# A change to a kernel

A Trainium2 kernel in Tile for eight cores. Each change is traced through the code before it is run; then its result is given, and at the end why.

## The inputs

From the reference program:

~~~python
D_MODEL = 2048
BATCH = 1
SEQ = 256
DEPTH = 2
SSD_HEADS = 32
SSD_HEAD_DIM = 64
SSD_WIDTH = SSD_HEADS * SSD_HEAD_DIM
SSD_STATE = 128
SSD_GROUPS = 4
SSD_CONV = 4
SSD_CHUNK = 128
SSD_CONV_DIM = SSD_WIDTH + 2 * SSD_GROUPS * SSD_STATE
DT_MIN = 0.001
DT_MAX = 0.1
SB_HEADS = 16
SB_HEAD_DIM = 128
SB_WIDTH = SB_HEADS * SB_HEAD_DIM
SB_BLOCK = 128
IN_DIM = SSD_WIDTH + SSD_CONV_DIM + SSD_HEADS + 3 * SB_WIDTH
MIX_WIDTH = SSD_WIDTH + SB_WIDTH
POOL_WINDOWS = (2, 4, 8, 16)
POOL_GROUP = D_MODEL // len(POOL_WINDOWS)
D_FF = 4 * D_MODEL
EPS = 1e-6
kernel_name = 'hybrid_ssd_stickbreak_pool_trunk'
_drawn_inputs = setup_float32
def setup_float32(seed: int = 0) -> dict:
    key = jax.random.key(0)
    ks = jax.random.split(key, 20)
    ne = (DEPTH + 1) // 2
    no = DEPTH // 2
    f32 = jnp.float32
    def normal(k, shape, s):
        return jax.random.normal(k, shape, f32) * s
    def gain(k, shape):
        return 1.0 + 0.02 * jax.random.normal(k, shape, f32)
    dt0 = jnp.exp(jax.random.uniform(ks[5], (ne, SSD_HEADS), f32, math.log(DT_MIN), math.log(DT_MAX)))
    return {
        'x': normal(ks[0], (BATCH, SEQ, D_MODEL), 1.0),
        'hyb_norm': gain(ks[1], (ne, D_MODEL)),
        'hyb_w_in': normal(ks[2], (ne, D_MODEL, IN_DIM), D_MODEL ** -0.5),
        'ssd_conv_w': normal(ks[3], (ne, SSD_CONV, SSD_CONV_DIM), SSD_CONV ** -0.5),
        'ssd_conv_b': normal(ks[4], (ne, SSD_CONV_DIM), 0.02),
        'ssd_dt_bias': dt0 + jnp.log(-jnp.expm1(-dt0)),
        'ssd_a_log': jnp.log(jax.random.uniform(ks[6], (ne, SSD_HEADS), f32, 1.0, 16.0)),
        'ssd_d': 1.0 + 0.1 * jax.random.normal(ks[7], (ne, SSD_HEADS), f32),
        'ssd_out_norm': gain(ks[8], (ne, SSD_WIDTH)),
        'sb_q_norm': gain(ks[9], (ne, SB_HEAD_DIM)),
        'sb_k_norm': gain(ks[10], (ne, SB_HEAD_DIM)),
        'hyb_w_out': normal(ks[11], (ne, MIX_WIDTH, D_MODEL), MIX_WIDTH ** -0.5),
        'pool_norm': gain(ks[12], (no, D_MODEL)),
        'pool_w': normal(ks[13], (no, len(POOL_WINDOWS), POOL_GROUP, POOL_GROUP), POOL_GROUP ** -0.5),
        'pool_b': normal(ks[14], (no, D_MODEL), 0.02),
        'pool_scale': gain(ks[15], (no, D_MODEL)),
        'mlp_norm': gain(ks[16], (DEPTH, D_MODEL)),
        'mlp_w_up': normal(ks[17], (DEPTH, D_MODEL, D_FF), D_MODEL ** -0.5),
        'mlp_w_down': normal(ks[18], (DEPTH, D_FF, D_MODEL), D_FF ** -0.5),
    }
def setup_float32(seed=0):
    import zlib
    import numpy as np
    out = dict(_drawn_inputs(seed))
    spreads = {}
    factors = {'ssd_conv_b': 3.349,
     'ssd_out_norm': 4.717,
     'sb_q_norm': 8.0,
     'sb_k_norm': 21.883,
     'pool_norm': 19.87,
     'pool_b': 15.188,
     'pool_scale': 17.9,
     'mlp_norm': 2.772}
    for name, (base, spread) in spreads.items():
        noise = np.random.default_rng([zlib.crc32(name.encode()), seed]).standard_normal(out[name].shape)
        drawn = base * np.exp(spread * noise) if base else spread * noise
        out[name] = __import__('jax').numpy.asarray(drawn.astype(out[name].dtype))
    for name, factor in factors.items():
        out[name] = (out[name] * factor).astype(out[name].dtype)
    return out
def setup_inputs():
    return {k: jnp.asarray(v).astype(jnp.bfloat16) for k, v in setup_float32(0).items()}
~~~

## The kernel

This version passes the check below.

~~~python
import ml_dtypes
import numpy as np
from concourse import bass, mybir
from concourse.replica_groups import get_hbm_peer
ALL = ("core_a", "core_b", "hbm")
GR = [list(range(8))]
BF = mybir.dt.bfloat16
F32 = mybir.dt.float32
ACT = mybir.ActivationFunctionType
OP = mybir.AluOpType
EPS = 1e-6
SYNC = mybir.DependencyInfo(mybir.DependencyClass.Sync, mybir.DependencyReason.DATA)
D = 2048
def input_shard_spec():
    return {
        "mlp_norm": (None, ALL),
        "pool_norm": (None, ALL),
        "pool_b": (None, ALL),
        "pool_scale": (None, ALL),
        "ssd_out_norm": (None, ALL),
        "ssd_dt_bias": (None, ALL),
        "ssd_a_log": (None, ALL),
        "ssd_d": (None, ALL),
        "pool_w": (None, ("core_a", "core_b"), None, "hbm"),
        "mlp_w_up": (None, None, ALL),
    }
def const_tables():
    i = np.arange(128)
    ident = np.eye(128)
    uinc = (i[:, None] <= i[None, :]) * 1.0
    ustr = (i[:, None] < i[None, :]) * 1.0
    lstr = (i[:, None] > i[None, :]) * 1.0
    ones = np.ones((128, 128))
    neg = -1e30 * (i[:, None] >= i[None, :])
    c = np.concatenate([ident, uinc, ones, uinc, neg, lstr], axis=1)
    pool = np.zeros((4, 128, 3, 128))
    for g, win in enumerate((2, 4, 8, 16)):
        t, tp = i[:, None], i[None, :]
        band = (t <= tp) & (t > tp - win)
        pool[g, :, 0, :] = band / np.minimum(tp + 1, win) - ident
        pool[g, :, 1, :] = band / win - ident
        pool[g, :, 2, :] = ((t - 128) > tp - win) / win
    b = ml_dtypes.bfloat16
    return c.astype(b), pool.reshape(4, 128, 384).astype(b)
def kernel(tc, ins, outs):
    nc = tc.nc
    V, S, G, T = nc.vector, nc.scalar, nc.gpsimd, nc.tensor
    cst_np, pool_np = const_tables()
    cst_d = nc.inline_tensor(cst_np, name="cst_tab")
    pool_d = nc.inline_tensor(pool_np, name="pool_tab")
    import contextlib
    with contextlib.ExitStack() as es:
        wp = es.enter_context(tc.tile_pool(name="wp", bufs=1))
        cp = es.enter_context(tc.tile_pool(name="cp", bufs=1))
        tp = es.enter_context(tc.tile_pool(name="tp", bufs=2))
        mx_es = contextlib.ExitStack()
        mp = mx_es.enter_context(tc.tile_pool(name="mp", bufs=1))
        mt = mx_es.enter_context(tc.tile_pool(name="mt", bufs=2))
        ps_dn = es.enter_context(tc.psum_pool(name="ps_dn", bufs=4))
        ps_up = es.enter_context(tc.psum_pool(name="ps_up", bufs=2))
        ps_ms = es.enter_context(tc.psum_pool(name="ps_ms", bufs=2))
        S.preload_act_table_set("natural_log_exp_and_others")
        def mc(name, shape, dt):
            return mp.tile(shape, dt, name=name)
        def ct(name, shape, dt):
            return cp.tile(shape, dt, name=name)
        es.enter_context(tc.manual_schedule())
        x = ins["x"]
        w_in = ins["hyb_w_in"]
        cst = ct("cst", [128, 768], BF)
        rows_h = mc("rows_h", [16, 128], BF)
        rows_c = mc("rows_c", [15, 128], BF)
        rows_s = mc("rows_s", [10, 128], BF)
        sml = mc("sml", [128, 12], BF)
        xt = [tp.tile([128, D], BF, name="allx_m") for h in range(2)]
        for q in range(2):
            for h in range(2):
                nc.sync.dma_start(
                    out=xt[h][:, q * 1024 : q * 1024 + 1024], in_=x[0, h * 128 : (h + 1) * 128, q * 1024 : q * 1024 + 1024]
                )
        nc.scalar.dma_start(out=cst[:, 0:128], in_=cst_d[:, 0:128])
        nc.scalar.dma_start(out=rows_h[:], in_=ins["hyb_norm"][0, :].rearrange("(a b) -> a b", b=128))
        ident, uinc, ones = cst[:, 0:128], cst[:, 128:256], cst[:, 256:384]
        mask3 = cst[:, 128:512]
        neg, lstr = cst[:, 512:640], cst[:, 640:768]
        sp = nc.sync.partition_id()
        ap_ = nc.scalar.partition_id()
        gp = nc.gpsimd.partition_id()
        vp = V.partition_id()
        par = V.snap(vp % 2)
        hist = []
        def wload(out, in_, flight=4, after=None):
            d = nc.sync.dma_start(out=out, in_=in_)
            if after is not None:
                tc.add_manual_dep(d.ins, after.ins.name, SYNC, reason="exchange first")
            if len(hist) >= flight:
                tc.add_manual_dep(d.ins, hist[-flight].ins.name, SYNC, reason="few in flight")
            hist.append(d)
        def wcols(start, n):
            return w_in[0, :, bass.ds(start, n)].rearrange("(k p) c -> p k c", p=128)
        w_xbc = wp.tile([128, 16, 512], BF, name="w_xbc")
        w_vz = wp.tile([128, 16, 512], BF, name="w_vz")
        w_v, w_z = w_vz[:, :, 0:256], w_vz[:, :, 256:512]
        w_bc, w_dt = w_xbc[:, :, 256:384], w_xbc[:, :, 384:388]
        w_qk = wp.tile([128, 16, 512], BF, name="w_qk")
        def load_in(dst, start, n):
            src = wcols(start, n)
            for k in range(0, 16, 4):
                wload(dst[:, k : k + 4, :], src[:, k : k + 4, :], 4)
        def load_bc(dst, start, n):
            src = wcols(start, n)
            for k in range(0, 16, 8):
                wload(dst[:, k : k + 8, :], src[:, k : k + 8, :], 4)
        load_in(w_xbc[:, :, 0:256], sp * 256 + 2048, 256)
        load_bc(w_bc, (sp // 2) * 128 + (sp % 2) * 512 + 4096, 128)
        wload(w_dt, wcols(sp * 4 + 5120, 4), 4)
        load_in(w_qk[:, :, 0:256], sp * 256 + 5152, 256)
        load_in(w_z, sp * 256, 256)
        load_in(w_qk[:, :, 256:512], sp * 256 + 7200, 256)
        load_in(w_v, sp * 256 + 9248, 256)
        cw, cb = ins["ssd_conv_w"], ins["ssd_conv_b"]
        rows2 = lambda ap: ap.rearrange("(a b) -> a b", b=128)
        abc = (ap_ // 2) * 128 + (ap_ % 2) * 512 + 2048
        gbc = (gp // 2) * 128 + (gp % 2) * 512 + 2048
        nc.scalar.dma_start(out=rows_c[0:4, :], in_=cw[0, :, bass.ds(ap_ * 256, 128)])
        nc.scalar.dma_start(out=rows_c[4:8, :], in_=cw[0, :, bass.ds(ap_ * 256 + 128, 128)])
        nc.scalar.dma_start(out=rows_c[8:12, :], in_=cw[0, :, bass.ds(abc, 128)])
        nc.gpsimd.dma_start(out=rows_c[12:14, :], in_=rows2(cb[0, bass.ds(gp * 256, 256)]))
        nc.gpsimd.dma_start(out=rows_c[14:15, :], in_=rows2(cb[0, bass.ds(gbc, 128)]))
        nc.scalar.dma_start(out=cst[:, 128:768], in_=cst_d[:, 128:768])
        nc.gpsimd.dma_start(out=sml[:, 0:4], in_=ins["ssd_dt_bias"][0, :].partition_broadcast(128))
        nc.gpsimd.dma_start(out=sml[:, 4:8], in_=ins["ssd_a_log"][0, :].partition_broadcast(128))
        nc.gpsimd.dma_start(out=sml[:, 8:12], in_=ins["ssd_d"][0, :].partition_broadcast(128))
        for r, n, ap in (
            (0, 2, ins["ssd_out_norm"][0, :]), (2, 1, ins["sb_q_norm"][0, :]), (3, 1, ins["sb_k_norm"][0, :]),
            (4, 2, ins["mlp_norm"][0, :]), (6, 2, ins["mlp_norm"][1, :]), (8, 2, ins["pool_norm"][0, :]),
        ):
            nc.gpsimd.dma_start(out=rows_s[r : r + n, :], in_=rows2(ap))
        ones_f = mc("ones_f", [128, 128], F32)
        V.memset(ones_f[:], 1.0)
        w_up, w_dn = [[None] * 2, [None] * 2], [None] * 2
        pending = []
        def load_up(layer, q, pool, name):
            src = ins["mlp_w_up"][layer].rearrange("(k p) c -> p k c", p=128)
            def piece(k, **kw):
                if k == 0:
                    w_up[layer][q] = pool.tile([128, 16, 512], BF, name=name)
                wload(w_up[layer][q][:, k : k + 2, :], src[:, k : k + 2, q * 512 : q * 512 + 512], **kw)
            pending.extend((piece, k) for k in range(0, 16, 2))
        def load_dn0(q, pool, name):
            src = ins["mlp_w_down"][0, bass.ds(sp * 1024 + q * 512, 512), :].rearrange("(k p) c -> p k c", p=128)
            def piece(kn, **kw):
                n, k = kn // 4, kn % 4
                if kn == 0:
                    w_dn[q] = pool.tile([128, 4, D], BF, name=name)
                wload(w_dn[q][:, k, n * 1024 : n * 1024 + 1024], src[:, k, n * 1024 : n * 1024 + 1024], **kw)
            pending.extend((piece, k) for k in range(8))
        def release(n, after=None, flight=3):
            for _ in range(min(n, len(pending))):
                fn, k = pending.pop(0)
                fn(k, after=after, flight=flight)
        w_out = wp.tile([128, 32, 256], BF, name="w_out")
        wo = ins["hyb_w_out"][0, :, bass.ds(sp * 256, 256)].rearrange("(k p) c -> p k c", p=128)
        for k in range(0, 32, 4):
            wload(w_out[:, k : k + 4, :], wo[:, k : k + 4, :])
        xo = ct("xo", [128, 2, 256], BF)
        wload(xo[:], x[0, :, bass.ds(sp * 256, 256)].rearrange("(h p) c -> p h c", p=128))
        load_up(0, 0, wp, "w_up0a")
        load_up(0, 1, wp, "w_up0b")
        release(6, flight=4)
        def inv_sqrt(out, in_):
            S.activation(out=out, in_=in_, func=ACT.Ln)
            S.activation(out=out, in_=out, func=ACT.Exp, scale=-0.5)
        def gather(dst, src, pat="R p f -> S p R f"):
            with tc.collective(replica_groups=GR, shared_outs=[dst], sems=1) as cc:
                (r,) = cc.sems
                inc = cc.remote_dma_broadcast_einops(dst, src, remote_sem=r, repeat=pat)
                cc.wait_inc(r, inc, acquire=[dst])
        def gathers(pairs):
            with tc.collective(replica_groups=GR, shared_outs=[d for d, _ in pairs], sems=len(pairs)) as cc:
                incs = [
                    cc.remote_dma_broadcast_einops(d, s_, remote_sem=r, repeat="R p f -> S p R f")
                    for (d, s_), r in zip(pairs, cc.sems)
                ]
                for (d, _), r, inc in zip(pairs, cc.sems, incs):
                    cc.wait_inc(r, inc, acquire=[d])
        class Block:
            def __init__(self, pairs, extra=0):
                self.pairs = [list(p) for p in pairs]
                self.es = contextlib.ExitStack()
                self.cc = self.es.enter_context(
                    tc.collective(replica_groups=GR, shared_outs=[p[0] for p in pairs], sems=len(pairs) + extra)
                )
                self.sems = list(self.cc.sems)
                self.incs = [None] * len(pairs)
            def send_free(self, i, j, src):
                self.incs[i] = self.cc.remote_dma_broadcast_einops(
                    self.pairs[i][0], src, remote_sem=self.sems[i], repeat="R p f -> S p R f", local_sem=self.sems[j]
                )
            def settle(self, j, src):
                self.cc.wait_inc(
                    self.sems[j], nc.gpsimd.remote_dma_broadcast_local_sem_inc, acquire_for_writing=[src],
                    block_collective=True,
                )
            def send(self, i, src=None, **pattern):
                dst, s0 = self.pairs[i]
                pattern = pattern or {"repeat": "R p f -> S p R f"}
                self.incs[i] = self.cc.remote_dma_broadcast_einops(
                    dst, s0 if src is None else src, remote_sem=self.sems[i], **pattern
                )
            def sibling(self, i, src, j=None):
                own = {} if j is None else {"local_sem": self.sems[j]}
                for arm in tc.SwitchCoreId([mybir.EngineType.Pool], n=128):
                    peer = get_hbm_peer(arm.pa)
                    self.cc.remote_dma(
                        self.pairs[i][0], src, remote_sem=self.sems[i], pid=peer.peer_pid,
                        routing_id=peer.peer_routing_id, dma_engine_mask=peer.peer_dma_mask, **own,
                    )
                    if own:
                        self.cc.wait_inc(
                            self.sems[j], peer.peer_dma_mask.bit_count(), acquire_for_writing=[src], block_collective=True
                        )
                    self.incs[i] = peer.peer_dma_mask.bit_count()
            def exchange(self, i, src):
                self.send(i, src, rearrange="R p S f -> S p R f")
            def wait(self, i):
                self.cc.wait_inc(self.sems[i], self.incs[i], acquire=[self.pairs[i][0]])
            def close(self):
                self.es.close()
        junk = ct("junk", [128, 256], BF)
        junk2 = tp.tile([128, 8, 256], BF, name="po")
        ss4 = mc("ss4", [128, 2, 2], F32)
        g_ps = ps_ms.tile([128, 16], BF, name="ms")
        T.transpose(g_ps[:], rows_h[:], ident[0:16, 0:16])
        g_h = mc("g_h", [128, 16], F32)
        V.tensor_copy(g_h[:], g_ps[:])
        hT = mc("hT", [128, 16, 256], BF)
        eps_c = mc("eps_c", [128, 1], F32)
        V.memset(eps_c[:], EPS)
        xp = mc("xp", [128, 3, 260], BF)
        V.memset(xp[:, :, 0:4], 0.0)
        def xpose(q, h, n_dve):
            tr = ps_dn.tile([128, 8, 128], BF, name="dn")
            for j in range(8):
                k = q * 8 + j
                T.transpose(tr[:, j, :], xt[h][:, k * 128 : (k + 1) * 128], ident)
            V.tensor_tensor(
                out=hT[:, q * 8 : q * 8 + n_dve, h * 128 : (h + 1) * 128], in0=tr[:, 0:n_dve, :],
                in1=g_h[:, q * 8 : q * 8 + n_dve].unsqueeze(2).to_broadcast([128, n_dve, 128]), op=OP.mult,
            )
            for j in range(n_dve, 8):
                S.activation(
                    out=hT[:, q * 8 + j, h * 128 : (h + 1) * 128], in_=tr[:, j, :], func=ACT.Copy,
                    scale=g_h[:, q * 8 + j : q * 8 + j + 1],
                )
        for q in range(2):
            for h in range(2):
                S.activation(
                    out=junk2[:, 0:4, :].rearrange("p a b -> p (a b)"), in_=xt[h][:, q * 1024 : q * 1024 + 1024],
                    func=ACT.Square, accum_out=ss4[:, q, h : h + 1],
                )
        xpose(0, 0, 8)
        xpose(0, 1, 8)
        xpose(1, 0, 8)
        xpose(1, 1, 5)
        def proj_t(ps, w, ks=range(16)):
            for k in ks:
                T.matmul(ps, lhsT=w[:, k, :], rhs=hT[:, k, :], start=(k == 0), stop=(k == 15))
        def proj(ps, w, h, ks=range(16)):
            for k in ks:
                T.matmul(ps, lhsT=hT[:, k, h * 128 : h * 128 + 128], rhs=w[:, k, :], start=(k == 0), stop=(k == 15))
        px = [ps_up.tile([128, 256], F32, name="up") for _ in range(2)]
        w_x = [w_xbc[:, :, 0:128], w_xbc[:, :, 128:256]]
        proj_t(px[0][:], w_x[0], range(8))
        proj_t(px[1][:], w_x[1], range(8))
        rx = mc("rx", [128, 2], F32)
        V.tensor_tensor(out=rx[:], in0=ss4[:, 0, :], in1=ss4[:, 1, :], op=OP.add)
        V.tensor_scalar(out=rx[:], in0=rx[:], scalar1=1.0 / D, scalar2=EPS, op0=OP.mult, op1=OP.add)
        inv_sqrt(rx[:], rx[:])
        def row_bcast(dst_ps, col):
            for h in range(2):
                df = mt.tile([128, 128], F32, name="dg_f")
                V.tensor_scalar(out=df[:], in0=ident, scalar1=col[:, h : h + 1], scalar2=None, op0=OP.mult)
                T.matmul(dst_ps[:, h * 128 : (h + 1) * 128], lhsT=ones_f[:], rhs=df[:], start=True, stop=True)
        vr_ps = ps_ms.tile([128, 15], BF, name="ms")
        T.transpose(vr_ps[:], rows_c[:], ident[0:15, 0:15])
        vcc = mc("vcc", [128, 15], F32)
        V.tensor_copy(vcc[:], vr_ps[:])
        dgc = tp.tile([128, 12, 128], BF, name="rv")
        def conv_diag(b):
            for j in range(4 * b, 4 * b + 4):
                V.tensor_scalar(out=dgc[:, j, :], in0=ident, scalar1=vcc[:, j : j + 1], scalar2=None, op0=OP.mult)
        conv_diag(0)
        for b in range(2):
            proj_t(px[b][:], w_x[b], range(8, 16))
        rxb_ps = ps_ms.tile([128, 256], F32, name="ms")
        row_bcast(rxb_ps, rx)
        rxb = mc("rxb", [128, 256], F32)
        S.copy(rxb[:], rxb_ps[:])
        conv_diag(1)
        V.tensor_tensor(out=xp[:, 0, 4:260], in0=px[0][:], in1=rxb[:], op=OP.mult)
        V.tensor_tensor(out=xp[:, 1, 4:260], in0=px[1][:], in1=rxb[:], op=OP.mult)
        conv_diag(2)
        def conv(ps, b):
            for tap in range(4):
                T.matmul(
                    ps, lhsT=dgc[:, 4 * b + tap, :], rhs=xp[:, b, 1 + tap : 257 + tap], start=(tap == 0), stop=(tap == 3)
                )
        def sig_act(out, in_):
            S.activation(out=out, in_=in_, func=ACT.Exp, scale=-1.0)
            S.activation(out=out, in_=out, func=ACT.Ln, bias=1.0)
            S.activation(out=out, in_=out, func=ACT.Exp, scale=-1.0)
        pbc = ps_ms.tile([128, 256], F32, name="ms")
        proj_t(pbc[:], w_bc)
        xh = mc("xh", [128, 2, 256], F32)
        pxc = []
        for b in range(2):
            pxc.append(ps_dn.tile([128, 256], F32, name="dn"))
            conv(pxc[b][:], b)
        V.tensor_tensor(out=xp[:, 2, 4:260], in0=pbc[:], in1=rxb[:], op=OP.mult)
        for b in range(2):
            V.tensor_scalar(
                out=xh[:, b, :], in0=pxc[b][:], scalar1=vcc[:, 12 + b : 13 + b], scalar2=-80.0, op0=OP.add, op1=OP.max
            )
        xe = mc("xe", [128, 2, 256], F32)
        sig_act(xe[:], xh[:])
        dps = ps_ms.tile([128, 2, 4], F32, name="ms")
        for h in range(2):
            proj(dps[:, h, :], w_dt, h)
        pbc_c = ps_dn.tile([128, 256], F32, name="dn")
        conv(pbc_c[:], 2)
        smf = mc("smf", [128, 12], F32)
        V.tensor_copy(smf[:], sml[:])
        nega = mc("nega", [128, 4], F32)
        S.activation(out=nega[:], in_=smf[:, 4:8], func=ACT.Exp)
        dtr = mc("dtr", [128, 2, 4], F32)
        for h in range(2):
            V.scalar_tensor_tensor(
                out=dtr[:, h, :], in0=dps[:, h, :], scalar=rx[:, h : h + 1], in1=smf[:, 0:4], op0=OP.mult, op1=OP.add
            )
        dta = mc("dta", [128, 2, 4], F32)
        dt = mc("dt", [128, 2, 4], F32)
        da = mc("da", [128, 2, 4], F32)
        S.activation(out=dta[:], in_=dtr[:], func=ACT.Abs)
        S.activation(out=dta[:], in_=dta[:], func=ACT.Exp, scale=-1.0)
        S.activation(out=dta[:], in_=dta[:], func=ACT.Ln, bias=1.0)
        bh = mc("bh", [128, 256], F32)
        V.tensor_scalar(out=bh[:], in0=pbc_c[:], scalar1=vcc[:, 14:15], scalar2=-80.0, op0=OP.add, op1=OP.max)
        be = mc("be", [128, 256], F32)
        sig_act(be[:], bh[:])
        xc = mc("xc", [128, 2, 256], BF)
        V.tensor_tensor(out=xc[:], in0=xe[:], in1=xh[:], op=OP.mult)
        def up_tile():
            return ps_up.tile([128, 256], F32, name="up")
        qkT = mc("qkT", [128, 2, 2, 256], BF)
        def qk_a(ps):
            t = mt.tile([128, 256], F32, name="qk_t")
            V.tensor_tensor(out=t[:], in0=ps, in1=rxb[:], op=OP.mult)
            sq = mt.tile([128, 256], BF, name="qk_sq")
            S.activation(out=sq[:], in_=t[:], func=ACT.Square)
            return t, sq
        def qk_b(sq):
            sp_ = ps_ms.tile([128, 256], F32, name="ms")
            T.matmul(sp_[:], lhsT=ones, rhs=sq[:], start=True, stop=True)
            r = mt.tile([128, 256], F32, name="qk_r")
            S.activation(out=r[:], in_=sp_[:], func=ACT.Ln, scale=1.0 / 128, bias=eps_c[:])
            S.activation(out=r[:], in_=r[:], func=ACT.Exp, scale=-0.5)
            return r
        def qk_c(t, r, i, a):
            V.scalar_tensor_tensor(
                out=qkT[:, i, a, :], in0=t[:], scalar=qn[:, i : i + 1], in1=r[:], op0=OP.mult, op1=OP.mult
            )
        E = mc("E", [128, 3, 512], BF)
        Lh = mc("Lh", [128, 2, 4, 128], BF)
        Dh = mc("Dh", [128, 4, 128], BF)
        def seg(i, sb, lb):
            sg = ps_dn.tile([128, 4, 128], F32, name="dn")
            for h in range(4):
                if sb == lb:
                    T.matmul(sg[:, h, :], lhsT=Lh[:, sb, h, :], rhs=uinc, start=True, stop=True)
                else:
                    T.matmul(sg[:, h, :], lhsT=Lh[:, 0, h, :], rhs=ones, start=True, stop=False)
                    T.matmul(sg[:, h, :], lhsT=Dh[:, h, :], rhs=uinc, start=False, stop=True)
            S.activation(out=E[:, i, :], in_=sg[:].rearrange("p a b -> p (a b)"), func=ACT.Exp)
        pq = [None] * 2
        pq[0] = up_tile()
        proj_t(pq[0][:], w_qk[:, :, 0:128])
        V.scalar_tensor_tensor(out=dt[:], in0=dtr[:], scalar=0.0, in1=dta[:], op0=OP.max, op1=OP.add)
        V.scalar_tensor_tensor(
            out=da[:], in0=dt[:], scalar=-1.0, in1=nega[:].unsqueeze(1).to_broadcast([128, 2, 4]), op0=OP.mult, op1=OP.mult
        )
        for h in range(4):
            V.tensor_scalar(out=Lh[:, 0, h, :], in0=lstr, scalar1=da[:, 0, h : h + 1], scalar2=None, op0=OP.mult)
        tq0, sq0 = qk_a(pq[0][:])
        pq[1] = up_tile()
        proj_t(pq[1][:], w_qk[:, :, 128:256], range(8))
        xtp = ps_dn.tile([128, 2, 2, 128], BF, name="dn")
        for c in range(2):
            for b in range(2):
                T.transpose(xtp[:, c, b, :], xc[:, b, c * 128 : c * 128 + 128], ident)
        proj_t(pq[1][:], w_qk[:, :, 128:256], range(8, 16))
        bcs = mc("bcs", [128, 256], BF)
        V.tensor_tensor(out=bcs[:], in0=be[:], in1=bh[:], op=OP.mult)
        gsa = [tp.tile([128, 8, 258], BF, name="allx_m") for _ in range(2)]
        bsib = mc("bsib", [128, 256], BF)
        am = [tp.tile([128, 8, 256], BF, name="po") for h in range(2)]
        al1 = [tp.tile([128, 8, 258], BF, name="rv") for h in range(2)]
        bb = Block(
            [(bsib[:], None)] + [(gsa[h][:].bitcast(F32), None) for h in range(2)] + [(am[h][:], None) for h in range(2)]
            + [(al1[h][:].bitcast(F32), None) for h in range(2)]
        )
        bb.sibling(0, bcs[:])
        bb.wait(0)
        seg(0, 0, 0)
        rq0 = qk_b(sq0)
        for h in range(4):
            V.tensor_scalar(out=Dh[:, h, :], in0=ones, scalar1=da[:, 1, h : h + 1], scalar2=None, op0=OP.mult)
        tq1, sq1 = qk_a(pq[1][:])
        vr2_ps = ps_ms.tile([128, 10], BF, name="ms")
        T.transpose(vr2_ps[:], rows_s[:], ident[0:10, 0:10])
        vc = ct("vc", [128, 10], F32)
        V.tensor_copy(vc[:], vr2_ps[:])
        qn = mc("qn", [128, 2], F32)
        V.tensor_scalar(out=qn[:, 0:1], in0=vc[:, 2:3], scalar1=128 ** -0.5, scalar2=None, op0=OP.mult)
        V.tensor_copy(qn[:, 1:2], vc[:, 3:4])
        pz = [None] * 2
        pz[0] = up_tile()
        proj_t(pz[0][:], w_z[:, :, 0:128], range(8))
        seg(1, 0, 1)
        for h in range(4):
            V.tensor_scalar(out=Lh[:, 1, h, :], in0=lstr, scalar1=da[:, 1, h : h + 1], scalar2=None, op0=OP.mult)
        qk_c(tq0, rq0, 0, 0)
        rq1 = qk_b(sq1)
        xdt = mc("xdt", [128, 2, 256], BF)
        for c in range(2):
            V.tensor_tensor(
                out=xdt[:, c, :].rearrange("p (a b) -> p a b", a=4),
                in0=xtp[:, c, :, :].rearrange("p a (q b) -> p (a q) b", q=2),
                in1=dt[:, c, :].unsqueeze(2).to_broadcast([128, 4, 64]), op=OP.mult,
            )
        proj_t(pz[0][:], w_z[:, :, 0:128], range(8, 16))
        zr = [mc(f"zr{b}", [128, 256], F32) for b in range(2)]
        ze = [mc(f"ze{b}", [128, 256], F32) for b in range(2)]
        def gate_z(b):
            V.tensor_tensor(out=zr[b][:], in0=pz[b][:], in1=rxb[:], op=OP.mult)
            V.tensor_scalar(out=zr[b][:], in0=zr[b][:], scalar1=-80.0, scalar2=None, op0=OP.max)
            sig_act(ze[b][:], zr[b][:])
        seg(2, 1, 1)
        bc = mc("bc", [128, 2, 256], BF)
        V.tensor_copy(bc[:, bass.ds(par, 1), :], bcs[:].unsqueeze(1))
        V.tensor_copy(bc[:, bass.ds(1 - par, 1), :], bsib[:].unsqueeze(1))
        gate_z(0)
        qk_c(tq1, rq1, 0, 1)
        pz[1] = up_tile()
        proj_t(pz[1][:], w_z[:, :, 128:256], range(8))
        cbp = ps_dn.tile([128, 3, 128], F32, name="dn")
        T.matmul(cbp[:, 0:2, :].rearrange("p a b -> p (a b)"), lhsT=bc[:, 0, 0:128], rhs=bc[:, 1, :], start=True, stop=True)
        T.matmul(cbp[:, 2, :], lhsT=bc[:, 0, 128:256], rhs=bc[:, 1, 128:256], start=True, stop=True)
        cbm = mc("cbm", [128, 3, 128], BF)
        V.tensor_tensor(
            out=cbm[:].rearrange("p a b -> p (a b)"), in0=cbp[:].rearrange("p a b -> p (a b)"), in1=mask3, op=OP.mult
        )
        W = mc("W", [128, 3, 4, 128], BF)
        for i in range(3):
            V.tensor_tensor(
                out=W[:, i, :, :], in0=E[:, i, :].rearrange("p (a b) -> p a b", a=4),
                in1=cbm[:, i, :].unsqueeze(1).to_broadcast([128, 4, 128]), op=OP.mult,
            )
        proj_t(pz[1][:], w_z[:, :, 128:256], range(8, 16))
        gate_z(1)
        dcol = mc("dcol", [128, 2], F32)
        for b in range(2):
            for q in range(2):
                V.tensor_copy(
                    dcol[q * 64 : q * 64 + 64, b : b + 1], smf[q * 64 : q * 64 + 64, 8 + 2 * b + q : 9 + 2 * b + q]
                )
        pk = [None] * 2
        pk[0] = up_tile()
        proj_t(pk[0][:], w_qk[:, :, 256:384], range(8))
        yp = [ps_dn.tile([128, 256], F32, name="dn") for _ in range(2)]
        y1 = [mc(f"y1_{b}", [128, 256], F32) for b in range(2)]
        gsq = mc("gsq", [128, 2, 256], BF)
        for b in range(2):
            for h in range(2 * b, 2 * b + 2):
                q = (h % 2) * 64
                hs = slice(h * 64, h * 64 + 64)
                T.matmul(yp[b][q : q + 64, 0:128], lhsT=xdt[:, 0, hs], rhs=W[:, 0, h, :], start=True, stop=True)
                T.matmul(yp[b][q : q + 64, 128:256], lhsT=xdt[:, 0, hs], rhs=W[:, 1, h, :], start=True, stop=False)
                T.matmul(yp[b][q : q + 64, 128:256], lhsT=xdt[:, 1, hs], rhs=W[:, 2, h, :], start=False, stop=True)
            V.scalar_tensor_tensor(
                out=y1[b][:], in0=xc[:, b, :], scalar=dcol[:, b : b + 1], in1=yp[b][:], op0=OP.mult, op1=OP.add
            )
            V.tensor_tensor(out=y1[b][:], in0=y1[b][:], in1=zr[b][:], op=OP.mult)
        proj_t(pk[0][:], w_qk[:, :, 256:384], range(8, 16))
        tk0, sk0 = qk_a(pk[0][:])
        gx = mc("gx", [128, 2, 258], BF)
        for b in range(2):
            V.tensor_tensor(out=y1[b][:], in0=y1[b][:], in1=ze[b][:], op=OP.mult)
            S.activation(out=gsq[:, b, :], in_=y1[b][:], func=ACT.Square)
        pk[1] = up_tile()
        proj_t(pk[1][:], w_qk[:, :, 384:512], range(8))
        proj_t(pk[1][:], w_qk[:, :, 384:512], range(8, 16))
        rk0 = qk_b(sk0)
        gss_ps = ps_ms.tile([128, 2], F32, name="ms")
        for c in range(2):
            for b in range(2):
                T.matmul(
                    gss_ps[:, c : c + 1], lhsT=gsq[:, b, c * 128 : c * 128 + 128], rhs=ones[:, 0:1],
                    start=(b == 0), stop=(b == 1),
                )
        tk1, sk1 = qk_a(pk[1][:])
        qk_c(tk0, rk0, 1, 0)
        for b in range(2):
            V.tensor_scalar(
                out=gx[:, :, b * 128 : b * 128 + 128], in0=y1[b][:].rearrange("p (h t) -> p h t", h=2),
                scalar1=vc[:, b : b + 1], scalar2=None, op0=OP.mult,
            )
        for h in range(2):
            V.tensor_copy(gx[:, h, 256:258].bitcast(F32), gss_ps[:, h : h + 1])
        for h in range(2):
            bb.send(1 + h, gx[:, h, :].bitcast(F32))
        release(3, after=bb.cc.last_trigger, flight=4)
        for h in range(2):
            bb.wait(1 + h)
        def scores(cols, blocks):
            zp = ps_dn.tile([128, cols], F32, name="dn")
            for c, kb, qb, diag in blocks:
                for a in range(2):
                    o = zp[:, c + a * 128 : c + a * 128 + 128]
                    T.matmul(
                        o, lhsT=qkT[:, 1, a, kb * 128 : kb * 128 + 128], rhs=qkT[:, 0, a, qb * 128 : qb * 128 + 128],
                        start=True, stop=not diag,
                    )
                    if diag:
                        T.matmul(o, lhsT=ident, rhs=neg, start=False, stop=True)
            return zp
        def softplus_act(zp, cols):
            l = mt.tile([128, cols], F32, name=f"sp_l{cols}", bufs=1)
            S.activation(out=l[:], in_=zp[:], func=ACT.Abs)
            S.activation(out=l[:], in_=l[:], func=ACT.Exp, scale=-1.0)
            S.activation(out=l[:], in_=l[:], func=ACT.Ln, bias=1.0)
            return l
        def softplus_s(zp, l, cols):
            s = mt.tile([128, cols], BF, name=f"sp_s{cols}", bufs=1)
            V.scalar_tensor_tensor(out=s[:], in0=zp[:], scalar=0.0, in1=l[:], op0=OP.max, op1=OP.add)
            return s
        def softplus_l(zp, l):
            V.scalar_tensor_tensor(out=l[:], in0=zp[:], scalar=0.0, in1=l[:], op0=OP.min, op1=OP.subtract)
        def weights(l, bt, cols):
            V.tensor_sub(l[:], l[:], bt[:])
            w = mt.tile([128, cols], BF, name=f"sp_w{cols}", bufs=1)
            S.activation(out=w[:], in_=l[:], func=ACT.Exp)
            return w
        vb = mc("vb", [128, 2, 256], BF)
        pv = [None] * 2
        pv[0] = up_tile()
        proj(pv[0][:], w_v, 0, range(8))
        rk1 = qk_b(sk1)
        proj(pv[0][:], w_v, 0, range(8, 16))
        qk_c(tk1, rk1, 1, 1)
        S.activation(out=vb[:, 0, :], in_=pv[0][:], func=ACT.Copy, scale=rx[:, 0:1])
        pv[1] = up_tile()
        proj(pv[1][:], w_v, 1, range(4))
        zA = scores(256, [(0, 0, 0, True)])
        zB = scores(512, [(0, 0, 1, False), (256, 1, 1, True)])
        lA = softplus_act(zA, 256)
        lB = softplus_act(zB, 512)
        proj(pv[1][:], w_v, 1, range(4, 16))
        sA = softplus_s(zA, lA, 256)
        softplus_l(zA, lA)
        btA = ps_ms.tile([128, 256], F32, name="ms")
        T.matmul(btA[:], lhsT=lstr, rhs=sA[:], start=True, stop=True)
        wA = weights(lA, btA, 256)
        V.tensor_scalar(out=vb[:, 1, :], in0=pv[1][:], scalar1=rx[:, 1:2], scalar2=None, op0=OP.mult)
        sB = softplus_s(zB, lB, 512)
        softplus_l(zB, lB)
        sout = [None] * 2
        def out_ssd(h, groups):
            sout[h] = sout[h] or [ps_dn.tile([128, 2, 256], F32, name="dn") for _ in range(2)]
            for g in groups:
                for k in range(4 * g, 4 * g + 4):
                    T.matmul(
                        sout[h][g // 2][:, g % 2, :],
                        lhsT=gsa[h][:, k // 2, (k % 2) * 128 : (k % 2) * 128 + 128],
                        rhs=w_out[:, k, :], start=(k % 4 == 0), stop=(k % 4 == 3),
                    )
        def out_acc(h):
            acc[h] = ct(f"x1_{h}", [128, 256], F32)
            for g in range(4):
                V.scalar_tensor_tensor(
                    out=acc[h][:], in0=sout[h][g // 2][:, g % 2, :], scalar=gr[:, g, h : h + 1],
                    in1=acc[h][:] if g else xo[:, h, :], op0=OP.mult, op1=OP.add,
                )
        acc = [None] * 2
        mA = [ct(f"mA{h}", [128, 256], BF) for h in range(2)]
        out_ssd(0, range(3))
        avA = ps_ms.tile([128, 256], F32, name="ms")
        for a in range(2):
            T.matmul(
                avA[:, a * 128 : a * 128 + 128], lhsT=vb[:, 0, a * 128 : a * 128 + 128], rhs=wA[:, a * 128 : a * 128 + 128],
                start=True, stop=True,
            )
        S.copy(mA[0][:], avA[:])
        bb.send(3, mA[0][:])
        bb.wait(3)
        release(2, after=bb.cc.last_trigger, flight=4)
        btB = ps_ms.tile([128, 512], F32, name="ms")
        T.matmul(btB[:, 0:256], lhsT=lstr, rhs=sB[:, 0:256], start=True, stop=False)
        T.matmul(btB[:, 0:256], lhsT=ones, rhs=sB[:, 256:512], start=False, stop=True)
        T.matmul(btB[:, 256:512], lhsT=lstr, rhs=sB[:, 256:512], start=True, stop=True)
        wB = weights(lB, btB, 512)
        gr = ct("gr", [128, 4, 2], F32)
        for h in range(2):
            gs = gsa[h][:, :, 256:258].bitcast(F32).rearrange("p (g c) o -> p g (c o)", c=2)
            V.tensor_tensor(out=gr[:, :, h], in0=gs[:, :, 0], in1=gs[:, :, 1], op=OP.add)
        V.tensor_scalar(out=gr[:], in0=gr[:], scalar1=1.0 / 512, scalar2=EPS, op0=OP.mult, op1=OP.add)
        inv_sqrt(gr[:], gr[:])
        out_ssd(0, range(3, 4))
        out_ssd(1, range(2))
        avB = ps_ms.tile([128, 256], F32, name="ms")
        for a in range(2):
            o, vs = avB[:, a * 128 : a * 128 + 128], slice(a * 128, a * 128 + 128)
            T.matmul(o, lhsT=vb[:, 0, vs], rhs=wB[:, vs], start=True, stop=False)
            T.matmul(o, lhsT=vb[:, 1, vs], rhs=wB[:, 256 + a * 128 : 384 + a * 128], start=False, stop=True)
        S.copy(mA[1][:], avB[:])
        bb.send(4, mA[1][:])
        bb.wait(4)
        release(1, after=bb.cc.last_trigger, flight=4)
        out_acc(0)
        def out_attn(h):
            ps = ps_up.tile([128, 256], F32, name="up")
            for k in range(16):
                T.matmul(
                    ps[:], lhsT=am[h][:, k // 2, (k % 2) * 128 : (k % 2) * 128 + 128], rhs=w_out[:, 16 + k, :],
                    start=(k == 0), stop=(k == 15),
                )
            return ps
        def evac(banks):
            po = tp.tile([128, 8, 256], BF, name="po")
            pof = po[:].rearrange("p a b -> p (a b)")
            for n in range(4):
                o = pof[:, n * 512 : n * 512 + 512]
                if n % 2 == 0:
                    V.tensor_copy(o, banks[n][:])
                else:
                    S.copy(o, banks[n][:])
            return po
        def fold(rv):
            for n in (4, 2, 1):
                V.tensor_tensor(out=rv[:, 0:n, :], in0=rv[:, 0:n, :], in1=rv[:, n : 2 * n, :], op=OP.add)
            return rv[:, 0, :]
        def prep_norm(tag, h, xb, gcol):
            tr = ps_ms.tile([128, 2, 128], BF, name="ms")
            for j in range(2):
                T.transpose(tr[:, j, :], xb[:, j * 128 : j * 128 + 128], ident)
            xg = ct(f"xg_{tag}{h}", [128, 258], BF)
            S.activation(out=junk[:, 0:256], in_=xb[:], func=ACT.Square, accum_out=xg[:, 256:258].bitcast(F32))
            V.tensor_tensor(
                out=xg[:, 0:256].rearrange("p (a b) -> p a b", a=2), in0=tr[:],
                in1=vc[:, gcol : gcol + 2].unsqueeze(2).to_broadcast([128, 2, 128]), op=OP.mult,
            )
            return xg
        def send_x2(h, blk, i):
            tr = ps_ms.tile([128, 2, 128], BF, name="ms")
            for j in range(2):
                T.transpose(tr[:, j, :], x2b[h][:, j * 128 : j * 128 + 128], ident)
            ssp = ct(f"ssp{h}", [128, 1], F32)
            S.activation(out=junk[:, 0:256], in_=x2b[h][:], func=ACT.Square, accum_out=ssp[:])
            xgp[h] = ct(f"xg_p{h}", [128, 256], BF)
            V.tensor_tensor(
                out=xgp[h][:].rearrange("p (a b) -> p a b", a=2), in0=tr[:],
                in1=vc[:, 8:10].unsqueeze(2).to_broadcast([128, 2, 128]), op=OP.mult,
            )
            blk.send_free(i + 1, 11 + h, ssp[:])
            blk.sibling(i, xgp[h][:], 13 + h)
            blk.settle(11 + h, ssp[:])
        xgp = [None] * 2
        def mean_sq(tag, h, allx):
            tot = ct(f"tot_{tag}{h}", [128, 1], F32)
            V.reduce_sum(out=tot[:], in_=allx[:, :, 256:258].bitcast(F32).rearrange("p a b -> p (a b)"), axis=mybir.AxisListType.X)
            V.tensor_scalar(out=tot[:], in0=tot[:], scalar1=1.0 / D, scalar2=EPS, op0=OP.mult, op1=OP.add)
            return tot
        def up_blocks(layer, allx, u, f0, nf, hook):
            pu = ps_up.tile([128, nf, 128], F32, name="up")
            for f in range(f0, f0 + nf):
                hook(f)
                for k in range(16):
                    mm = T.matmul(
                        pu[:, f - f0, :], lhsT=w_up[layer][f // 4][:, k, (f % 4) * 128 : (f % 4) * 128 + 128],
                        rhs=allx[:, k // 2, (k % 2) * 128 : (k % 2) * 128 + 128], start=(k == 0), stop=(k == 15),
                    )
            hook(("e", f0))
            r = tp.tile([128, 4, 128], BF, name="r")
            S.activation(out=r[:, 0:nf, :], in_=pu[:], func=ACT.Relu)
            V.tensor_tensor(out=u[:, f0 : f0 + nf, :], in0=r[:, 0:nf, :], in1=r[:, 0:nf, :], op=OP.mult)
        def hooked(hooks):
            def hook(i):
                for fn in hooks.get(i, ()):
                    fn()
            return hook
        def down0(banks, u, g, hook):
            for n in range(4):
                hook(g * 4 + n)
                for k in range(g * 4, g * 4 + 4):
                    T.matmul(
                        banks[n][:], lhsT=u[:, k, :], rhs=w_dn[g][:, k % 4, n * 512 : n * 512 + 512],
                        start=(k == 0), stop=(k == 7),
                    )
        def u_tile():
            return tp.tile([128, 8, 128], BF, name="u")
        def dn_banks():
            return [ps_dn.tile([128, 512], F32, name="dn") for _ in range(4)]
        x2, x3 = [None] * 2, [None] * 2
        x1 = acc
        al3, tot1, tot3, red, zb = ([None] * 2 for _ in range(5))
        xsib = [ct(f"xsib{h}", [128, 256], BF) for h in range(2)]
        ssa = [ct(f"ssa{h}", [128, 8, 1], F32) for h in range(2)]
        w_pl = wp.tile([128, 4, 256], BF, name="w_pl")
        mtab = ct("mtab", [128, 384], BF)
        plb = ct("plb", [128, 2, 256], BF)
        bsc = ct("bsc", [128, 256], F32)
        def load_pool():
            srcs = [
                (w_pl[:, 0:2, :], ins["pool_w"][0, 0, bass.ds((sp % 2) * 256, 256), :].rearrange("(k p) c -> p k c", p=128)),
                (w_pl[:, 2:4, :], ins["pool_w"][0, 0, bass.ds(256 - (sp % 2) * 256, 256), :].rearrange("(k p) c -> p k c", p=128)),
                (mtab[:], pool_d[bass.ds(sp // 2, 1), :, :].rearrange("a p s -> (a p) s")),
                (plb[:, 0, :], ins["pool_b"][0, :].partition_broadcast(128)),
                (plb[:, 1, :], ins["pool_scale"][0, :].partition_broadcast(128)),
            ]
            pending.extend(((lambda i, **kw: wload(*srcs[i], **kw)), i) for i in range(5))
        mx_es.close()
        dp = es.enter_context(tc.tile_pool(name="dp", bufs=1))
        w_d1 = [dp.tile([128, 4, 8, 256], BF, name="w_dn1"), None]
        def load_dn1():
            src = ins["mlp_w_down"][1, :, bass.ds(sp * 256, 256)].rearrange("(r f p) c -> p f r c", f=8, p=128)
            def piece(i, **kw):
                f, r = i // 2, (i % 2) * 4
                if i == 8:
                    w_d1[1] = wp.tile([128, 4, 8, 256], BF, name="w_up0a")
                wload(w_d1[f // 4][:, f % 4, r : r + 4, :], src[:, f, r : r + 4, :], **kw)
            pending.extend((piece, i) for i in range(16))
        def late_loads():
            load_dn0(0, wp, "w_xbc")
            load_dn0(1, wp, "w_vz")
            load_pool()
            load_up(1, 0, wp, "w_qk")
            load_up(1, 1, wp, "w_out")
            load_dn1()
        def after_mixer(h, ps):
            xb = ct(f"x1b{h}", [128, 256], BF)
            V.tensor_add(xb[:], acc[h][:], ps[:])
            xg = prep_norm("a", h, xb, 4)
            bb.send(5 + h, xg[:].bitcast(F32))
            bb.wait(5 + h)
            V.tensor_add(acc[h][:], acc[h][:], ps[:])
        late_loads()
        pa = out_attn(0)
        out_ssd(1, range(2, 3))
        after_mixer(0, pa)
        release(4, after=bb.cc.last_trigger, flight=6)
        release(25, flight=4)
        out_ssd(1, range(3, 4))
        release(12)
        release(4, flight=2)
        out_acc(1)
        pa1 = out_attn(1)
        def resid_mlp0(h):
            x2[h] = ct(f"x2_{h}", [128, 256], F32)
            V.scalar_tensor_tensor(out=x2[h][:], in0=red[h][:, 0, :], scalar=ris[h][:], in1=x1[h][:], op0=OP.mult, op1=OP.add)
            if h == 0:
                V.tensor_tensor(out=bsc[:], in0=plb[:, 0, :], in1=plb[:, 1, :], op=OP.mult)
            V.tensor_add(x2[h][:], x2[h][:], bsc[:])
        x2b, ris = [None] * 2, [None] * 2
        def fold_mlp0(h):
            ris[h] = ct(f"ri1_{h}", [128, 1], F32)
            V.reciprocal(ris[h][:], tot1[h][:])
            r = fold(red[h])
            x2b[h] = ct(f"x2b{h}", [128, 256], BF)
            V.scalar_tensor_tensor(out=x2b[h][:], in0=r, scalar=ris[h][:], in1=x1[h][:], op0=OP.mult, op1=OP.add)
        rp = [None] * 2
        def pool_r(h):
            rr = ct(f"tot_p{h}", [128, 1], F32)
            V.reduce_sum(out=rr[:], in_=ssa[h][:].rearrange("p a b -> p (a b)"), axis=mybir.AxisListType.X)
            V.tensor_scalar(out=rr[:], in0=rr[:], scalar1=1.0 / D, scalar2=EPS, op0=OP.mult, op1=OP.add)
            inv_sqrt(rr[:], rr[:])
            rp[h] = rr
        def pool_z(h):
            zps = ps_ms.tile([128, 256], F32, name="ms")
            for k in range(4):
                x = (xgp[h], xsib[h])[k // 2]
                T.matmul(
                    zps[:], lhsT=x[:, (k % 2) * 128 : (k % 2) * 128 + 128], rhs=w_pl[:, k, :],
                    start=(k == 0), stop=(k == 3),
                )
            zb[h] = ct(f"zb{h}", [128, 256], BF)
            V.scalar_tensor_tensor(out=zb[h][:], in0=zps[:], scalar=rp[h][:], in1=plb[:, 1, :], op0=OP.mult, op1=OP.mult)
        def pool_y(h):
            yp2 = ps_ms.tile([128, 256], F32, name="ms")
            T.matmul(yp2[:], lhsT=mtab[:, h * 128 : h * 128 + 128], rhs=zb[h][:], start=True, stop=(h == 0))
            if h == 1:
                T.matmul(yp2[:], lhsT=mtab[:, 256:384], rhs=zb[0][:], start=False, stop=True)
            x3b[h] = ct(f"x3b{h}", [128, 256], BF)
            V.tensor_add(x3b[h][:], yp2[:], x2[h][:])
            yps[h] = yp2
        x3b, yps = [None] * 2, [None] * 2
        uA = u_tile()
        up_blocks(0, al1[0], uA, 0, 4, hooked({1: [lambda: after_mixer(1, pa1)]}))
        bb.close()
        up_blocks(0, al1[0], uA, 4, 4, hooked({}))
        for h in range(2):
            tot1[h] = mean_sq("a", h, al1[h])
        for h in range(2):
            red[h] = tp.tile([128, 8, 256], BF, name="allx_m")
        al3[0] = tp.tile([128, 8, 258], BF, name="rv")
        al3[1] = dp.tile([128, 8, 258], BF, name="allx_p", bufs=2)
        PA, PB = ((0, 2), (2, 2), (4, 4)), ((0, 4), (4, 4))
        def hidden(ua, pieces):
            return [ua[:, f0 * 1024 : (f0 + nf) * 1024].rearrange("p (r f) -> p r f", r=8) for f0, nf in pieces]
        va = hidden(dp.tile([128, 8192], BF, name="u_a"), PA)
        dsts = []
        for h in range(2):
            dsts += [red[h][:], xsib[h][:], ssa[h][:], al3[h][:].bitcast(F32)]
        banksA = dn_banks()
        down0(banksA, uA, 0, hooked({}))
        ca = Block([(d, None) for d in dsts + va], 4)
        uB = u_tile()
        up_blocks(0, al1[1], uB, 0, 2, hooked({}))
        down0(banksA, uA, 1, hooked({}))
        po0 = evac(banksA)
        ca.exchange(0, po0[:])
        ca.wait(0)
        def chain_p(h):
            send_x2(h, ca, 4 * h + 1)
            if h == 1:
                release(2, after=ca.cc.last_trigger, flight=4)
            resid_mlp0(h)
            ca.wait(4 * h + 1)
            ca.wait(4 * h + 2)
        def chain_c(h):
            ca.send(4 * h + 3, prep_norm("c", h, x3b[h], 6)[:].bitcast(F32))
            ca.wait(4 * h + 3)
            x3[h] = ct(f"x3_{h}", [128, 256], F32)
            V.tensor_add(x3[h][:], yps[h][:], x2[h][:])
            if h == 1:
                release(8, after=ca.cc.last_trigger, flight=8)
        hk = hooked({("e", 2): [lambda: fold_mlp0(0)]})
        up_blocks(0, al1[1], uB, 2, 4, hk)
        up_blocks(0, al1[1], uB, 6, 2, hk)
        chain_p(0)
        banksB = dn_banks()
        hk = hooked({2: [lambda: pool_r(0), lambda: pool_z(0)], 3: [lambda: pool_y(0)], 4: [lambda: chain_c(0)]})
        down0(banksB, uB, 0, hk)
        down0(banksB, uB, 1, hk)
        po1 = evac(banksB)
        ca.exchange(4, po1[:])
        ca.wait(4)
        def up1(allx, pieces, hooks, sends):
            hook = hooked(hooks)
            u = u_tile()
            for (f0, nf), send in zip(pieces, sends):
                up_blocks(1, allx, u, f0, nf, hook)
                send(u[:, f0 : f0 + nf, :].rearrange("p f t -> p (f t)"))
        def down1(ps, pieces, views, blocks, hooks):
            hook = hooked(hooks)
            for f in blocks:
                f0, d = next((f0, d) for (f0, nf), d in zip(pieces, views) if f0 <= f < f0 + nf)
                for r in range(8):
                    hook((f, r))
                    T.matmul(
                        ps[:], lhsT=d[:, r, (f - f0) * 128 : (f - f0) * 128 + 128], rhs=w_d1[f // 4][:, f % 4, r, :],
                        start=(f == 0 and r == 0), stop=(f == 7 and r == 7),
                    )
        def finish(h, ps):
            ri = ct(f"ri3_{h}", [128, 1], F32)
            V.reciprocal(ri[:], tot3[h][:])
            x4 = ct(f"x4_{h}", [128, 256], BF)
            V.scalar_tensor_tensor(out=x4[:], in0=ps[:], scalar=ri[:], in1=x3[h][:], op0=OP.mult, op1=OP.add)
            fin = dp.tile([128, 8, 256], BF, name="allx_p", bufs=2)
            gather(fin[:], x4[:])
            nc.sync.dma_start(out=outs[0][0, h * 128 : (h + 1) * 128, :], in_=fin[:].rearrange("p a b -> p (a b)"))
        held = []
        def send_a(i):
            def send(u):
                ca.send(8 + i, u)
                ca.wait(8 + i)
            return send
        up1(al3[0], PA, {2: [lambda: fold_mlp0(1)], 5: [lambda: chain_p(1), lambda: send_a(1)(held[0]), lambda: release(2, after=ca.cc.last_trigger, flight=4)], ("e", 4): [lambda: pool_r(1)]}, [send_a(0), held.append, held.append])
        psA = ps_dn.tile([128, 256], F32, name="dn")
        down1(psA, PA, va, range(4), {(0, 0): [lambda: pool_z(1)], (0, 6): [lambda: pool_y(1)], (1, 4): [lambda: chain_c(1), lambda: send_a(2)(held[1])]})
        tot3[0] = mean_sq("c", 0, al3[0])
        ca.close()
        vb_ = hidden(wp.tile([128, 8192], BF, name="w_up0b"), PB)
        cb1 = Block([(d, None) for d in vb_])
        up1(al3[1], PB, {}, [lambda u: cb1.send(0, u), lambda u: cb1.send(1, u)])
        cb1.wait(0)
        cb1.wait(1)
        cb1.close()
        tot3[1] = mean_sq("c", 1, al3[1])
        psB = ps_dn.tile([128, 256], F32, name="dn")
        down1(psA, PA, va, range(4, 8), {})
        finish(0, psA)
        down1(psB, PB, vb_, range(8), {})
        finish(1, psB)
~~~

## The check

Each version is built for the chip and then run in the instruction-level simulator with its race detector on. The run must end, and the outputs must be finite and agree with the reference within bounds. A version can fail by a data race, a semaphore race, a deadlock, NaN or inf, wrong values, a read of memory that it has not written, or a refusal by the build. The simulator fills memory that was never written with NaN and refuses most reads of bytes that still belong to an earlier tile. Tile gives a tile its slot at its first write; tiles of one tag take their slots in the order in which the code first writes them, while other ready work may be reordered; a deadlock over slots is found when the kernel is built.

## Change 1, to the kernel above

~~~diff
--- before.py
+++ after.py
@@ -762,6 +762,7 @@
         out_ssd(1, range(3, 4))
         release(12)
         release(4, flight=2)
+        release(2, flight=3)
         out_acc(1)
         pa1 = out_attn(1)
         def resid_mlp0(h):
@@ -884,9 +885,9 @@
                 ca.send(8 + i, u)
                 ca.wait(8 + i)
             return send
-        up1(al3[0], PA, {2: [lambda: fold_mlp0(1)], 5: [lambda: chain_p(1), lambda: send_a(1)(held[0]), lambda: release(2, after=ca.cc.last_trigger, flight=4)], ("e", 4): [lambda: pool_r(1)]}, [send_a(0), held.append, held.append])
+        up1(al3[0], PA, {2: [lambda: fold_mlp0(1)], 5: [lambda: chain_p(1)], ("e", 4): [lambda: pool_r(1)]}, [send_a(0), send_a(1), held.append])
         psA = ps_dn.tile([128, 256], F32, name="dn")
-        down1(psA, PA, va, range(4), {(0, 0): [lambda: pool_z(1)], (0, 6): [lambda: pool_y(1)], (1, 4): [lambda: chain_c(1), lambda: send_a(2)(held[1])]})
+        down1(psA, PA, va, range(4), {(0, 0): [lambda: pool_z(1)], (0, 6): [lambda: pool_y(1)], (1, 4): [lambda: chain_c(1), lambda: send_a(2)(held[0])]})
         tot3[0] = mean_sq("c", 0, al3[0])
         ca.close()
         vb_ = hidden(wp.tile([128, 8192], BF, name="w_up0b"), PB)
~~~

### Trace

1. The diff, hunk by hunk.
   - Hunk 1 adds `release(2, flight=3)` after `release(4, flight=2)`. It pops two weight pieces onto the sync queue before `out_acc(1)`.
   - Hunk 2 drops `send_a(1)(held[0])` and one `release(2, ...)` from hook 5. The send list becomes `[send_a(0), send_a(1), held.append]`, touching `ca` pairs 9 and 10.
   - Hunk 3 makes `down1` send `held[0]` instead of `held[1]` through `send_a(2)`.

2. Piece count.
   - Layer 0 up gives 16 pieces. Releases of 6, 3, 2 and 1 leave 4.
   - `late_loads` adds 8+8 (down 0), 5 (pool), 8+8 (up 1) and 16 (down 1), which is 53, so 57.
   - `release(4)` finishes up 0, leaving 53. `release(25)` takes 16+5+4, leaving 28. `release(12)` takes 4+8, leaving 16. `release(4, flight=2)` takes down 1 pieces 0 to 3, leaving 12.
   - The new call takes pieces 4 and 5, `chain_p(1)` takes 6 and 7, and `chain_c(1)` takes 8 to 15.
   - Before the change, 4 and 5 went in `chain_p(1)`, 6 and 7 in hook 5. The total still reaches zero.

3. Do pieces 4 and 5 write a legal place so early? Piece i has f = i // 2 and r = 0 or 4, so both write `w_d1[0][:, 2, ...]`. That is the `dp` tile `w_dn1`, 4·8·256·2 = 16384 bytes per partition. It takes its space at piece 0, which is already issued on the same sync queue. The wait for the old `mp`/`mt` tiles is therefore already owed there. No tile is first written earlier than before: piece 8, which takes tag `w_up0a`, still sits in `chain_c(1)`.

4. Could the two added DMAs stall the sync queue in a cycle? `flight=3` ties piece 4 to `hist[-3]`, which is piece 1, and piece 5 to piece 2. Both are earlier DMAs on that queue. Neither addition names a later Pool trigger, and the old space's readers are mixer instructions traced earlier. No cycle forms.

5. Are all weights loaded before they are read? `down1(psA, ..., range(4))` reads f = 0 to 3, hence pieces 0 to 7. Pieces 6 and 7 are traced at hook 5 of `up1`, before `down1`. Reads of f = 4 to 7 come in the later `down1` call, after pieces 8 to 15. Tile follows these writes, so the DMA completion is awaited.

6. The sends, run by hand. `PA` is (0,2), (2,2), (4,4).
   - Trip one: `send_a(0)` sends `u[:, 0:2, :]`, 256 columns, on index 8.
   - Trip two: `send_a(1)` sends `u[:, 2:4, :]`, 256 columns, on index 9, and `va[1]` is columns 2048 to 4096 as 8 × 256.
   - Trip three: `held.append` receives `u[:, 4:8, :]`, 512 columns.
   - `held` now has one entry, so `held[0]` matches `va[2]`, 8 × 512, index 10. No remaining line reads `held[1]`.

7. Semaphores. `dsts + va` is 8 + 3 = 11 pairs, plus 4 extras, so indices 0 to 14. The extras are 11 to 14 in `send_x2`. Index 9 is sent once and waited once, as is 10, each on its own semaphore. Moving 9 ahead of 5 and 6 lets no other increment meet its wait.

8. Can the earlier wait on index 9 lock the cores? All eight run the same order: 8, 9, then `chain_p(1)` with 6 and 5, then 7 and 10. Send 9 needs the second up piece, which needs `al3[0]`, already received, and layer 1 up weights. Nothing a peer must send after its own wait on 9 feeds that. `fold_mlp0(1)` at f = 2 needs exchange 4, waited earlier. `chain_p(1)` still needs only the fold's `x2b[1]`.

9. Is a send source overwritten? `u` columns 0 to 8 are each written once, and the send of columns 2 to 4 follows the `V.tensor_tensor` that writes them. The next `u_tile()` comes in the second `up1`, after `ca.close()`, and uses the other of two slots beside it. `xgp[1]` and `ssp1` keep their local waits. The destination `va[1]` lies in `u_a`, declared in `shared_outs` when the block opens, and nothing writes it locally.

10. `chain_p(1)` takes its release with `after=ca.cc.last_trigger` directly after `send_x2`, so the trigger named there is still that of `send_x2`, not send 9. The removed release carried only a pacing dependency; no data wait left with it.

11. Weighing: piece count, held index, shapes, semaphores and order all close. The riskiest new access is the send of `u[:, 2:4, :]` into `va[1]` ahead of `chain_p(1)`. It is closed by its own `ca.wait(8 + i)` on index 9, by the `shared_outs` declaration and by the producing multiply traced before it. The expectation is a pass.

Verdict before the run: it passes the check (chance of passing: 90 in 100).

### Result

The version passed the check.

## Why change 1 passed

A near version read memory that it had not written, or went out of bounds:

~~~text
concourse.bass_interp.WorkerFailure: Worker process crashed during simulation: 1 (exit code 1), 2 (exit code 1), 3 (exit code 1), 5 (exit code 1), 6 (exit code 1), 7 (exit code 1), 8 (exit code 1)
Worker 1 raised RuntimeError: Attempt to read data for sbuf tensor w_up0a_2250 (id: 153) accessed memory that's potentially conflicting with
- w_up0a_196 (line 147, id: 19)
(The other workers' errors are in this exception's `raised`, and on stderr.)
~~~

From that version to this one:

~~~diff
--- before.py
+++ after.py
@@ -762,5 +762,5 @@
         out_ssd(1, range(3, 4))
         release(12)
-        release(2, flight=2)
+        release(4, flight=2)
         release(2, flight=3)
         out_acc(1)
~~~

The easiest place to break is the number of weight pieces issued. `load_dn1` queues 16, and nothing forces `pending` to be empty at the end: a short `release` simply leaves pieces unissued. The change removes `release(2, after=ca.cc.last_trigger, flight=4)` from hook 5 and adds `release(2, flight=3)` earlier. The sum after `release(12)` is 4 + 2 + 2 + 8 = 16, so pieces 8 to 15 all go out in `chain_c(1)`, before `down1(psA, PA, va, range(4, 8), {})`.

The near version has `release(2, flight=2)` where this one has `release(4, flight=2)`: 2 + 2 + 2 + 8 = 14. Pieces 14 and 15 are never issued. Both belong to f = 7, `w_d1[1][:, 3, ...]`, in the tile that reuses tag `w_up0a`. Its bytes there still belong to the layer 0 up weights, and the message names a read of `w_up0a_2250` conflicting with `w_up0a_196`. The read is likely the f = 7 matmul of `down1`; the message does not name the instruction. The deciding rule, that the simulator refuses most reads of bytes that still belong to an earlier tile, comes from the check's description and the message.

The moved send closes too: `send_a(1)` sends blocks 2 and 3 of `u` after their multiply, 256 columns from each core on index 9, into the 8 × 256 view `va[1]`. The wait declared there holds no engine by itself: later reads of `va[1]` on this core wait for the count. `held[0]` is then the 512-column piece for `va[2]`.

The trace in hindsight. The forecast was right, and step 2 decided it by counting all 16 `load_dn1` pieces; step 5 matched them to their readers. The recount agrees: 57, 53, 28, 16, 12, then 2, 2 and 8.

Step 10 is false in "The removed release carried only a pacing dependency": it also issued two loads, pieces 6 and 7, as step 2 records. Its conclusion that no data wait is lost stands, since those pieces now go out in `chain_p(1)`.

Step 1 lists three hunks where the diff prints two. Step 8 says that `chain_p(1)` needs only `x2b[1]`, but `resid_mlp0(1)` inside it also reads `red[1]`, `ris[1]`, `x1[1]` and `bsc`, all written by instructions traced earlier. In step 9 "columns 0 to 8" and "columns 2 to 4" are blocks of 128 columns. None of these changes a conclusion.

The other numbers hold: index 9 and 10, 11 pairs plus 4 extras, 16384 bytes and the `hist[-3]` targets recount correctly. The run settles the doubts on the early send and the early DMAs in the simulator only; the chip was not run. No step rested on left-out lines.

To carry over. When a change moves or removes a paced `release`, add up every remaining release against the queued pieces, and check that the last pieces are issued before the matmuls that read their tile.
